# A change to a kernel

A Trainium2 kernel in raw Bass for eight cores. Each change is traced through the code before it is run; then its result is given, and at the end why.

## The inputs

From the reference program:

~~~python
D_MODEL = 2048
BATCH = 4
SEQ = 2048
DEPTH = 1
DEC_BATCH = 128
DEC_SEQ = 4
SSD_WIDTH = D_MODEL
SSD_HEAD_DIM = 64
SSD_HEADS = SSD_WIDTH // SSD_HEAD_DIM
SSD_GROUPS = 4
SSD_STATE = 128
SSD_CONV = 4
SSD_CHUNK = 128
SSD_CONV_DIM = SSD_WIDTH + 2 * SSD_GROUPS * SSD_STATE
CF_WIDTH = D_MODEL
CF_CONV = 31
D_MIX = SSD_WIDTH + CF_WIDTH
IN_PROJ_DIM = SSD_WIDTH + SSD_CONV_DIM + SSD_HEADS + 2 * CF_WIDTH
FFN_DIM = ((8 * D_MODEL // 3 + 127) // 128) * 128
FFN_CONV = 3
EPS = 1e-5
def setup_inputs(seed: int = 0) -> dict:
    key = jax.random.key(seed)
    ks = jax.random.split(key, 28)
    f32 = jnp.float32
    nrm = lambda k, shape, s: jax.random.normal(k, shape, f32) * s
    H = SSD_HEADS
    dt0 = jnp.exp(jax.random.uniform(ks[0], (DEPTH, H), f32, math.log(1e-3), math.log(1e-1)))
    return {
        "x_prompt": nrm(ks[1], (BATCH, SEQ, D_MODEL), 1.0),
        "x_sample": nrm(ks[2], (DEC_BATCH, DEC_SEQ, D_MODEL), 1.0),
        "state_ssm": nrm(ks[3], (DEPTH, DEC_BATCH, H, SSD_HEAD_DIM, SSD_STATE), 0.1),
        "state_ssd_conv": nrm(ks[4], (DEPTH, DEC_BATCH, SSD_CONV - 1, SSD_CONV_DIM), 1.0),
        "state_cf_conv": nrm(ks[5], (DEPTH, DEC_BATCH, CF_CONV - 1, CF_WIDTH), 0.5),
        "state_ffn_conv": nrm(ks[6], (DEPTH, DEC_BATCH, FFN_CONV - 1, 2 * FFN_DIM), 1.0),
        "norm_mix_w": 1.0 + nrm(ks[7], (DEPTH, D_MODEL), 0.02),
        "w_in": nrm(ks[8], (DEPTH, D_MODEL, IN_PROJ_DIM), D_MODEL ** -0.5),
        "ssd_conv_w": nrm(ks[9], (DEPTH, SSD_CONV, SSD_CONV_DIM), SSD_CONV ** -0.5),
        "ssd_conv_b": nrm(ks[10], (DEPTH, SSD_CONV_DIM), 0.02),
        "ssd_dt_bias": dt0 + jnp.log(-jnp.expm1(-dt0)),
        "ssd_a_log": jnp.log(jax.random.uniform(ks[11], (DEPTH, H), f32, 1.0, 16.0)),
        "ssd_d": 1.0 + nrm(ks[12], (DEPTH, H), 0.1),
        "ssd_norm_w": 1.0 + nrm(ks[13], (DEPTH, SSD_WIDTH), 0.02),
        "cf_conv_w": nrm(ks[14], (DEPTH, CF_CONV, CF_WIDTH), CF_CONV ** -0.5),
        "cf_conv_b": nrm(ks[15], (DEPTH, CF_WIDTH), 0.02),
        "cf_ln_w": 1.0 + nrm(ks[16], (DEPTH, CF_WIDTH), 0.02),
        "cf_ln_b": nrm(ks[17], (DEPTH, CF_WIDTH), 0.02),
        "w_out": nrm(ks[18], (DEPTH, D_MIX, D_MODEL), D_MIX ** -0.5),
        "norm_ffn_w": 1.0 + nrm(ks[19], (DEPTH, D_MODEL), 0.02),
        "w_up": nrm(ks[20], (DEPTH, D_MODEL, 2 * FFN_DIM), D_MODEL ** -0.5),
        "ffn_conv_w": nrm(ks[21], (DEPTH, FFN_CONV, 2 * FFN_DIM), FFN_CONV ** -0.5),
        "ffn_conv_b": nrm(ks[22], (DEPTH, 2 * FFN_DIM), 0.02),
        "w_down": nrm(ks[23], (DEPTH, FFN_DIM, D_MODEL), FFN_DIM ** -0.5),
        "norm_final_w": 1.0 + nrm(ks[24], (D_MODEL,), 0.02),
    }
~~~

## The kernel

This version passes the check below. Parts that the changes do not touch are left out, as marked.

~~~python
import numpy as np
import concourse.bass as bass
import concourse.mybir as mybir
from concourse.bass_utils import run_bass_kernel_spmd
F32 = mybir.dt.float32
BF16 = mybir.dt.bfloat16
AF = mybir.ActivationFunctionType
ALU = mybir.AluOpType
D = 2048
NK = 16
H = 32
HP = 64
# ... lines 13 to 18 left out
NSEQ = 16
TS = 64
# ... lines 21 to 23 left out
TM = HALO + 1024 + TS
X0, W0 = 27, 30
NW = TM - W0
NY = TM - HALO
CH = 114
# ... lines 29 to 42 stand in the diff
    def __init__(self, nc, name, by=1):
        self.sem = nc.semaphore(name).__enter__()
        self.by = by
        self.value = 0
        self.after = {}
    def post(self, *keys):
        self.value += self.by
        for key in keys:
            self.after[key] = self.value
        return self.sem, self.by
# ... lines 53 to 57 left out
class Engine:
# ... lines 59 to 61 left out
    def wait_ge(self, signal, key):
        if isinstance(self.h, NoEngine):
            return
        value = signal.after[key]
        if self.past.get(id(signal), 0) < value:
            self.h.wait_ge(signal.sem, value)
            self.past[id(signal)] = value
# ... lines 69 to 71 left out
NORM_TILES = [("p", a, n) for a, n in PREFIX_TILES] + [("m", a, n) for a, n in main_tiles(0)]
XT, WT, YT = main_tiles(X0), main_tiles(W0), main_tiles(HALO)
UNITS = []
# ... lines 75 to 103 left out
def build_program():
    nc = bass.Bass("TRN2", target_bir_lowering=False)
    def dram_in(name, shape):
        return nc.dram_tensor(name, list(shape), F32, kind="ExternalInput").ap()
    def dram_out(name, shape):
        return nc.dram_tensor(name, list(shape), F32, kind="ExternalOutput").ap()
    xT = dram_in("xT", [128, NK, NP + TM])
    w_in = dram_in("w_in", [72, 128, 2048])
    w_dt = dram_in("w_dt", [128, NK * 32])
# ... lines 113 to 123 stand in the diff
    o_pssm = dram_out("o_pssm", [128, D])
    o_sssm = dram_out("o_sssm", [NSEQ, 128, D])
    o_x = dram_out("o_x", [NSX, 128, 51])
# ... lines 127 to 132 stand in the diff
    def pbf(i):
        return pb[i][:].bitcast(BF16)
# ... lines 135 to 139 left out
        def take(self, elements, dt=F32):
            nbytes = elements * (4 if dt is F32 else 2)
            a = self.at
            self.at = a + (nbytes + 3) // 4 * 4
            assert self.at <= self.size, (self.name, self.at, self.size)
            part = self.ap[:, a // 2:(a + nbytes + 1) // 2]
            return part.bitcast(F32) if dt is F32 else part
# ... lines 147 to 155 left out
    RF = Region(arena[:, f0:f0 + n_f // 2], n_f, "F")
    hTm = arena[:, a0:d0].rearrange("p (k t) -> p k t", k=NK)
    hTp = arena[:, b0:b0 + NK * NP].rearrange("p (k t) -> p k t", k=NK)
    mixcf = arena[:, b0:f0].rearrange("p (k t) -> p k t", k=NK)
# ... lines 160 to 162 left out
    x1 = arena[:, 0:2 * NK * NW].bitcast(F32).rearrange("p (k t) -> p k t", k=NK)
    gv = arena[:, b0:b0 + KH * NY].rearrange("p (k t) -> p k t", k=KH)
    xst = [arena[:, d0 + i * 2 * NK * 394:d0 + (i + 1) * 2 * NK * 394].bitcast(F32).rearrange("p (k t) -> p k t", k=NK) for i in range(2)]
# ... lines 166 to 195 stand in the diff
    RF.restart()
    hst = RE.take(2048).rearrange("p (g f) -> p g f", g=NG)
    hst_b = [RE.take(512, BF16) for _ in range(2)]
    decq = RE.take(NSEQ * H).rearrange("p (q h) -> p q h", q=NSEQ)
    ecs = RE.take((NCH + 1) * H).rearrange("p (c h) -> p c h", c=NCH + 1)
# ... lines 201 to 216 left out
    acc = [RW.take(XPRE) for _ in range(2)]
    dtf = work[:, acc_at // 2:acc_at // 2 + 2 * (NP + NW)].bitcast(F32)
    xcp = [RW.take(NP, BF16) for _ in range(2)]
    stx = [RW.take(51) for _ in range(2)]
# ... lines 221 to 227 stand in the diff
    Btok = RW.take(128, BF16)
    yoffs = RW.take(512, BF16)
    h0f = [RW.take(512) for _ in range(NH0)]
    h0b = RW.take(512, BF16)
# ... lines 232 to 238 stand in the diff
    Bm = [RF.take(128, BF16), RE.take(128, BF16)]
    Btoks = RF.take(128, BF16)
    RW.restart()
    RF.restart()
# ... lines 243 to 248 left out
    yg = [RW.take(NW) for _ in range(2)]
    sqz = RW.take(NW)
    lnt = [RW.take(NW), RF.take(NW)]
    RW.restart()
    RF.restart()
# ... lines 254 to 260 stand in the diff
    RW.restart()
    RW.take(1152)
    RW.take(NW)
    pre_f = [RW.take(FPRE, BF16) for _ in range(2)]
# ... lines 265 to 268 left out
    BANK = {}
    def banks(of, keys):
        for i, key in enumerate(keys):
# ... lines 272 to 296 left out
    mm_done = Signal(nc, "mm_done")
    act_wrote = Signal(nc, "act_wrote")
    dve_wrote = Signal(nc, "dve_wrote")
    pool_wrote = Signal(nc, "pool_wrote")
    cm_in = Signal(nc, "cm_in", 16)
    prm_in = Signal(nc, "prm_in", 16)
# ... lines 303 to 309 stand in the diff
    h0_in = [Signal(nc, "h0_in%d" % i, 16) for i in range(NH0)]
    h0_out = [Signal(nc, "h0_out%d" % i, 16) for i in range(NH0)]
    stx_out = [Signal(nc, "stx_out%d" % i, 16) for i in range(2)]
    stc_out = Signal(nc, "stc_out", 16)
    stf_out = [Signal(nc, "stf_out%d" % i, 16) for i in range(2)]
    pssm_out = Signal(nc, "pssm_out", 16)
# ... lines 316 to 322 stand in the diff
        if name in stage_end:
            E.h.drain().then_inc(*stage_end[name].post(key))
        for other in stage_end:
            if other != name:
                E.wait_ge(stage_end[other], key)
        if key == 1:
            for i in range(2):
                E.wait_ge(stx_out[i], ORDER[22 + i])
# ... lines 331 to 336 stand in the diff
        return ap.rearrange("p (q t) -> p q t", t=width)
    def heads(ap, n=8):
# ... lines 339 to 341 left out
    def pe_program(E):
        pe = E.h
        held = {}
        def take(bank, signal, key):
            if bank in held:
                E.wait_ge(*held[bank])
            held[bank] = (signal, key)
        def weights(unit):
            i = UNIT[unit]
            E.wait_ge(w_landed[i % NSLOT], i)
            return wsl[i % NSLOT][:, :].rearrange("p (k c) -> p k c", c=128)
        def gemm(key, n, w, rhs, nk, *more, first=True, last=True):
# ... lines 354 to 356 left out
            x.then_inc(*mm_done.post(key, *more))
        E.wait_ge(dve_wrote, "consts")
        E.wait_ge(wdt_in, 0)
# ... lines 360 to 366 left out
        def dt_tile(j):
            kind, a, n = NORM_TILES[j]
# ... lines 369 to 476 left out
        def piece(what, g, c=None):
# ... lines 478 to 500 left out
            elif what == "sm":
                n_ = g * NSEQ + c
                if c == 0:
                    take(3, dve_wrote, ("yoffs", g, NCH))
                    E.wait_ge(pool_wrote, ("Cm", g))
                E.wait_ge(act_wrote, ("h0b", n_))
                pe.matmul(pb[3][0:TS, :], lhsT=Cm[:, c, :], rhs=h0b, start=(c == 0), stop=(c == NSEQ - 1)).then_inc(*mm_done.post(("syoff", n_)))
                E.wait_ge(pool_wrote, ("Bm", n_))
# ... lines 509 to 514 left out
        def point():
            for at in left:
                for p in at:
# ... lines 518 to 536 stand in the diff
                last = t == 2
                take(BANK[("cg", s, t)], act_wrote, ("sg", s, t))
                gemm(("cg", s, t), n, wg, lambda k: hTm[:, k, c0:c0 + n], NK, *([("w", UNIT[("in", 56 + s, 0, 16)])] if last else []))
                point()
                take(BANK[("ca", s, t)], dve_wrote, ("u", s, t))
# ... lines 542 to 554 stand in the diff
                key = ("z", i, t)
                take(BANK[key], act_wrote, key)
                more = ([("w", UNIT[("in", i, 0, 16)])] if t == 2 else []) + ([END2] if i == 0 and t == 0 else [])
                gemm(key, n, w, lambda k: hTm[:, k, c0:c0 + n], NK, *more)
            if i == 6:
                for t, (c0, n) in enumerate(WT):
                    w0 = c0 - W0
                    take(4 + 2 * (t % 2), dve_wrote, ("lnm", t))
                    E.wait_ge(pool_wrote, ("lns", NK - 1))
# ... lines 564 to 572 left out
        for o in range(NK):
            w1, w2 = weights(("out", o, 16, 16)), weights(("out", o, 0, 16))
            for t, (c0, n) in enumerate(WT):
                a = c0 - W0
                take(BANK[("oc", o, t)], dve_wrote, ("x1", o, t))
                if o == 0 and t == 0:
                    E.wait_ge(act_wrote, ("lnout", NK - 1))
# ... lines 580 to 621 left out
    def act_program(E):
# ... lines 623 to 630 left out
        for j, (kind, a, n) in enumerate(NORM_TILES):
# ... lines 632 to 648 left out
        def dt_exps():
            for name, bank, out, n in (("wpre", 6, wpre, NPC), ("ecs", 4, ecs, NCH), ("wdec", 5, wdec, NCH), ("decC", 7, decC, NCH)):
                rows = 128 if name in ("wpre", "decC") else CH
# ... lines 652 to 666 left out
        for n_, s in enumerate(ORDER):
            w3, bias = pssd[:, s, 3:4], pssd[:, s, 4:5]
# ... lines 669 to 688 left out
            for t, (c0, n) in enumerate(XT):
# ... lines 690 to 693 left out
                else:
                    np_ = n - TS
# ... lines 696 to 719 left out
        def item_1(g, c, rows):
# ... lines 721 to 726 left out
            act.copy(out=Btok[0:rows, :], in_=pbf(7)[0:rows, 512:640]).then_inc(*act_wrote.post(("Btok", g, c)))
        def piece(what, g, c=None):
            if what == "s0":
                E.wait_ge(dve_wrote, ("xws", g))
                act.copy(out=Btoks[0:TS, :], in_=pbf(7)[0:TS, 512:640]).then_inc(*act_wrote.post(("Btoks", g)))
            elif what == "p1":
                if c == 0:
                    act.copy(out=hst_b[0], in_=hst[:, g, :]).then_inc(*act_wrote.post(("hstb", g, 0)))
                item_1(g, c, CH)
            elif what == "p2":
                if c < NCH - 1:
                    E.wait_ge(dve_wrote, ("hst", g, c))
                    act.copy(out=hst_b[(c + 1) % 2], in_=hst[:, g, :]).then_inc(*act_wrote.post(("hstb", g, c + 1)))
            elif what == "s1":
                item_1(g, NCH, TS)
            elif what == "ml":
# ... lines 743 to 746 left out
                act.copy(out=h0b, in_=h0f[n_ % NH0]).then_inc(*act_wrote.post(("h0b", n_)))
        left = iter(PIECES)
        def point():
            for at in left:
                for p in at:
# ... lines 752 to 762 stand in the diff
                n_ = 3 * s + t
                if n_ >= 2:
                    E.wait_ge(dve_wrote, ("u", (n_ - 2) // 3, (n_ - 2) % 3))
                act.activation(out=sg[n_ % 2][:, 0:n], in_=pb[BANK[("cg", s, t)]][:, 0:n], func=AF.Tanh, scale=0.5).then_inc(*act_wrote.post(("sg", s, t)))
                point()
# ... lines 768 to 777 stand in the diff
                E.wait_ge(dve_wrote, ("yg", i - 1))
            for t, (c0, n) in enumerate(WT):
                E.wait_ge(mm_done, ("z", i, t))
                act.activation(out=zs[:, c0 - W0:c0 - W0 + n], in_=pb[BANK[("z", i, t)]][:, 0:n], func=AF.Silu).then_inc(*act_wrote.post(("z", i, t)))
            if i < 6:
# ... lines 783 to 788 stand in the diff
                E.wait_ge(pool_wrote, ("ysum", i - 1))
            act.activation(out=sqz, in_=yg[i % 2], func=AF.Square).then_inc(*act_wrote.post(("sqz", i)))
            act.activation(out=xcx[:, i, :], in_=yg[i % 2], func=AF.Identity, scale=pn[:, i, 2:3]).then_inc(*act_wrote.post(("yw", i)))
            if i == 6:
                for t, (c0, n) in enumerate(WT):
                    E.wait_ge(dve_wrote, ("lnv", t))
                    act.activation(out=lacc_q[:, c0 - W0:c0 - W0 + n], in_=lacc_q[:, c0 - W0:c0 - W0 + n], func=AF.Sqrt, bias=epsb[:, 0:1], scale=1.0).then_inc(*act_wrote.post(("lnsd", t)))
# ... lines 796 to 802 stand in the diff
                E.wait_ge(mm_done, (name, t))
                b = 5 + t if name == "ys" else (1, 3, 5)[t]
                act.activation(out=acc_[:, c0 - shift:c0 - shift + n], in_=pb[b][:, 0:n], func=AF.Sqrt, scale=1.0 / D, bias=epsb[:, 0:1]).then_inc(*act_wrote.post((name, t)))
        root("ys", rstdy, WT, W0)
        for o in range(NK):
            E.wait_ge(dve_wrote, ("x1", o, 2))
            if o > 0:
                E.wait_ge(pool_wrote, ("x1sum", o - 1))
# ... lines 811 to 814 left out
        for hf, (k0, k1) in enumerate(FHALF):
            for s in range(k0, k1):
                for w_ in range(2):
# ... lines 818 to 821 left out
                    for t, (c0, n) in enumerate(WT):
                        b, p0 = BANK[("up", st, t)], c0 - W0
                        E.wait_ge(mm_done, ("up", st, t))
                        if t < 2:
                            act.copy(out=pre_f[pi][:, p0:p0 + n], in_=pb[b][:, 0:n]).then_inc(*act_wrote.post(("up", st, t)))
                        else:
                            np_ = n - TS
# ... lines 829 to 831 left out
                            act.copy(out=seqs(stf[pi][:, 0:32], 2), in_=seqs(pb[b][:, np_:n], 4)[:, :, 2:4]).then_inc(*act_wrote.post(("up", st, t)))
                    E.wait_ge(act_wrote, ("up", st, 2))
                    E.wait_ge(pool_wrote, ("hf", n_))
                    if w_ == 1 and n_ >= 2:
                        E.wait_ge(dve_wrote, ("gv", s - 1))
                    act.activation(out=acc_f[w_][:, 0:FLEN], in_=pre_f[pi][:, 2:FPRE], func=AF.Identity, scale=pffn[:, st, 2:3], bias=pffn[:, st, 3:4]).then_inc(*act_wrote.post(("tap_f", n_)))
                    if w_ == 1:
# ... lines 839 to 841 left out
                        act.activation(out=sgl[:, 0:FLEN], in_=acc_f[0][:, 0:FLEN], func=AF.Silu).then_inc(*act_wrote.post(("sgl", s)))
                        E.wait_ge(act_wrote, ("sgl", s))
                    n_ += 1
            for o in range(NK):
# ... lines 846 to 848 left out
                if o > 0:
                    E.wait_ge(pool_wrote, ("x2sum", o - 1))
                act.activation(out=sq5[:, 0:NY], in_=x1[:, o, 2:NW], func=AF.Square).then_inc(*act_wrote.post(("sq5", o)))
        root("n3", rstd2, YT, HALO)
    def dve_program(E):
        dve = E.h
        E.wait_ge(cm_in, 0)
# ... lines 856 to 862 stand in the diff
        E.wait_ge(act_wrote, "A")
        dve.tensor_scalar(out=A_bc, in0=A_bc, scalar1=-1.0, scalar2=None, op0=ALU.mult).then_inc(*dve_wrote.post("A"))
        for j, (kind, a, n) in enumerate(NORM_TILES):
# ... lines 866 to 873 left out
        def dt_tables():
# ... lines 875 to 885 left out
            dve.tensor_tensor(out=dA_p, in0=dt_p, in1=A_bc.unsqueeze(1).to_broadcast([128, NPC, H]), op=ALU.mult).then_inc(*dve_wrote.post("dA_p"))
# ... lines 887 to 963 left out
        def piece(what, g, c=None):
# ... lines 965 to 970 left out
            elif what == "p2":
# ... lines 972 to 974 left out
                E.wait_ge(pool_wrote, ("hst", g, c))
# ... lines 976 to 980 left out
            elif what == "sm":
                n_ = g * NSEQ + c
                E.wait_ge(mm_done, ("sst", n_))
                E.wait_ge(pool_wrote, ("h0d", n_))
# ... lines 985 to 988 left out
            elif what == "s3":
                y_out_(g, NCH, TS, slice(NCH * CH, NW), 5)
        left = iter(PIECES)
        def point():
            for at in left:
# ... lines 994 to 1006 stand in the diff
                sig = sg[n_ % 2]
                E.wait_ge(act_wrote, ("sg", s, t))
# ... lines 1009 to 1032 stand in the diff
            for p in at:
                piece(*p)
        stage_over(E, "dve", 2, END2)
        for i in range(NK):
# ... lines 1037 to 1048 left out
            if i == 6:
                for t, (c0, n) in enumerate(WT):
# ... lines 1051 to 1053 left out
                    dve.tensor_scalar(out=mean, in0=pb[4 + 2 * (t % 2)][:, 0:n], scalar1=1.0 / D, scalar2=None, op0=ALU.mult).then_inc(*dve_wrote.post(("lnm", t)))
# ... lines 1055 to 1072 left out
        for t, (c0, n) in enumerate(WT):
# ... lines 1074 to 1090 left out
        for t, (c0, n) in enumerate(WT):
# ... lines 1092 to 1122 left out
        for t, (c0, n) in enumerate(YT):
# ... lines 1124 to 1132 left out
    def pool_program(E):
        pool = E.h
        nxt = [0]
        def loads(upto):
            while nxt[0] < min(upto, len(UNITS)):
                i = nxt[0]
                nxt[0] += 1
                kind, s, k0, nk = UNITS[i]
# ... lines 1141 to 1157 left out
        def build_R(g, c):
            rows = TS if c == NCH else CH
# ... lines 1160 to 1164 left out
        def piece(what, g, c=None):
# ... lines 1166 to 1172 left out
            elif what == "s0":
# ... lines 1174 to 1177 left out
                x.then_inc(*pool_wrote.post(("Cm", g)))
# ... lines 1179 to 1182 left out
            elif what == "ml":
# ... lines 1184 to 1188 left out
                pool.tensor_scalar(out=Bm[c % 2][0:TS, :], in0=Btoks[0:TS, :], scalar1=sel_f[:, c:c + 1], scalar2=None, op0=ALU.mult).then_inc(*pool_wrote.post(("Bm", n_)))
                E.wait_ge(act_wrote, ("h0b", n_))
                pool.tensor_tensor(out=heads(h0f[n_ % NH0]), in0=heads(h0f[n_ % NH0]), in1=decq[:, c, 8 * g:8 * g + 8].unsqueeze(2).to_broadcast([128, 8, HP]), op=ALU.mult).then_inc(*pool_wrote.post(("h0d", n_)))
        left = iter(PIECES)
        def point():
            for at in left:
                for p in at:
# ... lines 1196 to 1214 stand in the diff
        stage_over(E, "pool", 2, END2)
        for i in range(NK):
# ... lines 1217 to 1222 stand in the diff
                        E.wait_ge(pool_wrote, ("lns", s - 1))
                        pool.tensor_tensor(out=lacc_s, in0=lacc_s, in1=mixcf[:, s, :], op=ALU.add).then_inc(*pool_wrote.post(("lns", s)))
            E.wait_ge(act_wrote, ("sqz", i))
            if i == 0:
                pool.tensor_copy(out=rstdy, in_=sqz).then_inc(*pool_wrote.post(("ysum", i)))
            else:
                E.wait_ge(pool_wrote, ("ysum", i - 1))
                pool.tensor_tensor(out=rstdy, in0=rstdy, in1=sqz, op=ALU.add).then_inc(*pool_wrote.post(("ysum", i)))
        stage_over(E, "pool", 3, END3)
        first = UNIT[("out", 0, 16, 16)]
        for o in range(NK):
            loads(first + 2 * o + NSLOT)
            E.wait_ge(act_wrote, ("sq2", o))
            if o == 0:
                pool.tensor_copy(out=rstd2, in_=sq2).then_inc(*pool_wrote.post(("x1sum", o)))
            else:
                E.wait_ge(pool_wrote, ("x1sum", o - 1))
                pool.tensor_tensor(out=rstd2, in0=rstd2, in1=sq2, op=ALU.add).then_inc(*pool_wrote.post(("x1sum", o)))
        loads(first + 2 * NK + NSLOT)
        stage_over(E, "pool", 4, END4)
        pool.dma_start(out=hist_f.rearrange("p s f -> p (s f)"), in_=st_f).then_inc(*histf_in.post(0))
        E.wait_ge(histf_in, 0)
# ... lines 1245 to 1263 left out
    def sp_program(E):
        sp = E.h
        def x_tile(j):
            kind, a, n = NORM_TILES[j]
# ... lines 1268 to 1272 left out
        sp.dma_start(out=cm[:, :], in_=c_m).then_inc(*cm_in.post(0))
        x_tile(0)
        sp.dma_start(out=prm[:, :], in_=prm_d).then_inc(*prm_in.post(0))
        for j in range(1, 6):
            x_tile(j)
        sp.dma_start(out=o_cf_old, in_=st_cf_old).then_inc(*old_out.post(0))
        for n_, s in enumerate(ORDER):
            E.wait_ge(act_wrote, ("xm", s, 2))
            sp.dma_start(out=o_x[s], in_=stx[n_ % 2]).then_inc(*stx_out[n_ % 2].post(s))
        def h0_load(n_):
            if n_ < len(H0S):
# ... lines 1284 to 1286 left out
                sp.dma_start(out=h0f[n_ % NH0], in_=st_ssm[q, :, g * 512:(g + 1) * 512]).then_inc(*h0_in[n_ % NH0].post(n_))
# ... lines 1288 to 1291 left out
        def piece(what, g, c=None):
            if what == "p2" and c == NCH - 1:
                E.wait_ge(dve_wrote, ("hst", g, c))
                sp.dma_start(out=o_pssm[:, g * 512:(g + 1) * 512], in_=hst[:, g, :]).then_inc(*pssm_out.post(g))
            elif what == "sm":
                n_ = g * NSEQ + c
                E.wait_ge(dve_wrote, ("h1", n_))
                sp.dma_start(out=o_sssm[c, :, g * 512:(g + 1) * 512], in_=h0f[n_ % NH0]).then_inc(*h0_out[n_ % NH0].post(n_))
                h0_load(n_ + NH0)
        left = iter(PIECES)
        def point():
            for at in left:
# ... lines 1304 to 1320 stand in the diff
            if o > 1:
                E.wait_ge(dve_wrote, ("x1", o - 2, 2))
            sp.dma_start(out=xr[o % 2], in_=xT[:, o, NP + W0:NP + TM]).then_inc(*xr_in[o % 2].post(o))
        n_ = 0
        for hf, (k0, k1) in enumerate(FHALF):
            for s in range(k0, k1):
                for w_ in range(2):
                    st = w_ * NKF + s
                    E.wait_ge(act_wrote, ("up", st, 2))
                    sp.dma_start(out=o_f[st], in_=stf[n_ % 2]).then_inc(*stf_out[n_ % 2].post(n_))
                    n_ += 1
        for t, (c0, n) in enumerate(YT):
# ... lines 1333 to 1338 stand in the diff
        E.wait_ge(stc_out, NK - 1)
        for i in range(2):
# ... lines 1341 to 1352 left out
def lay(a):
    return np.ascontiguousarray(np.asarray(a, dtype=np.float32))
def strips(w):
    w = lay(w)
    k, c = w.shape
    return lay(w.reshape(k // 128, 128, c // 128, 128).transpose(2, 1, 0, 3).reshape(c // 128, 128, k))
def by_feature(a):
    a = lay(a)
    r, c = a.shape
# ... lines 1362 to 1368 stand in the diff
    j = np.arange(TS)
    same = (j[:, None] // 4) == (j[None, :] // 4)
# ... lines 1371 to 1377 stand in the diff
    return {
        "w_in": strips(gemm),
        "w_dt": lay(w[:, C_DT:C_DT + 32].reshape(NK, 128, 32).transpose(1, 0, 2).reshape(128, NK * 32)),
        "w_out": strips(inputs["w_out"][0]),
# ... lines 1382 to 1387 stand in the diff
    b, half = core // 2, core % 2
    x = lay(inputs["x_prompt"][b])
    cols = np.zeros((NP + TM, D), np.float32)
    cols[NP + HALO:NP + HALO + 1024] = x[half * 1024:half * 1024 + 1024]
    if half:
# ... lines 1393 to 1421 stand in the diff
def rows_of(a):
    a = lay(a)
    return a.transpose(2, 0, 1).reshape(a.shape[2], -1)
def kernel(**inputs):
# ... lines 1426 to 1447 left out
    return tuple(np.ascontiguousarray(a) for a in (y_prompt, y_sample, p_ssm, p_ssdc, p_cfc, p_ffc, s_ssm, s_ssdc, s_cfc, s_ffc))
~~~

## The check

Each version is built for the chip and then run in the instruction-level simulator with its race detector on. The run must end, and the outputs must be finite and agree with the reference within bounds. A version can fail by a data race, a semaphore race, a deadlock, NaN or inf, wrong values, a read of memory that it has not written, or a refusal by the build. The simulator fills memory that was never written with NaN and refuses most reads of bytes that still belong to an earlier tile.

## Change 1, to the kernel above

~~~diff
--- before.py
+++ after.py
@@ -29,14 +29,20 @@
 NCH = 9
 PC = 128
 NPC = 8
-MB = (0, 394, 757, 1120)
+MB = (0, 392, 760, 1120)
 PB = (0, 342, 683, 1024)
 XPRE = 1029 + 7 * NSEQ
 FPRE = 1026 + 6 * NSEQ
 XLEN, FLEN = XPRE - 3, FPRE - 2
 KH = 22
 FHALF = ((0, KH), (KH, NKF))
-NSLOT = 5
+NSLOT = 4
+PH = 8
+MP = 132
+MU = MP + NSEQ
+MS = 1 + MP + 5 * NSEQ
+MO = 209
+MV = 129 + NSEQ
 NH0 = 3
 ORDER = list(range(16, 24)) + list(range(16))
 class Signal:
@@ -113,11 +119,12 @@
     w_out = dram_in("w_out", [16, 128, 4096])
     w_up = dram_in("w_up", [86, 128, 2048])
     w_down = dram_in("w_down", [16, 128, NKF * 128])
-    prm_d = dram_in("prm", [128, 1125])
-    c_m = dram_in("c_m", [128, 528])
+    prm_d = dram_in("prm", [128, 741])
+    c_m = dram_in("c_m", [128, 544])
+    w_cf = dram_in("w_cf", [NK, 128, 320])
     st_ssm = dram_in("st_ssm", [NSEQ, 128, D])
     st_x = dram_in("st_x", [128, NSX * 48])
-    st_cf = dram_in("st_cf", [NK, 128, NSEQ * 34])
+    st_cf = dram_in("st_cf", [NK, 128, PH * NSEQ * 5])
     st_cf_old = dram_in("st_cf_old", [NSEQ, 26, D])
     st_f = dram_in("st_f", [128, 86 * 32])
     o_y = dram_out("o_y", [128, NK, NY])
@@ -127,6 +134,8 @@
     o_cf = dram_out("o_cf", [NK, 128, 94])
     o_cf_old = dram_out("o_cf_old", [NSEQ, 26, D])
     o_f = dram_out("o_f", [86, 128, 34])
+    d_u = [nc.dram_tensor("d_u%d" % i, [PH * 128, MU], BF16, kind="Internal").ap() for i in range(2)]
+    d_v = [nc.dram_tensor("d_v%d" % i, [PH * 128, MV], BF16, kind="Internal").ap() for i in range(2)]
     def sb(name, shape, dt=F32):
         return nc.sbuf_tensor(name, list(shape), dt).__enter__()
     pb = [nc.psum_tensor("pb%d" % i, [128, 512], F32).__enter__() for i in range(8)]
@@ -166,30 +175,31 @@
     def xc(s):
         return xcx[:, s, :] if s < 16 else xcbc[:, s - 16, :]
     wsl = [sb("wsl%d" % i, [128, 2048], BF16) for i in range(NSLOT)]
-    cm = sb("cm", [128, 528])
-    cmb = sb("cmb", [128, 512], BF16)
+    cm = sb("cm", [128, 544])
+    cmb = sb("cmb", [128, 528], BF16)
     ones_f = sb("ones_f", [128, 128])
     ones_b = sb("ones_b", [128, 128], BF16)
-    prm = sb("prm_s", [128, 1125])
+    prm = sb("prm_s", [128, 741])
     epsb = sb("epsb", [128, 1])
     decC = sb("decC", [128, NCH, H])
     dAh = sb("dAh", [128, NCH + 1, H], BF16)
     dAl = sb("dAl", [128, NCH + 1, H], BF16)
-    n_w = 28928
+    n_w = 33944
     work = sb("work", [128, n_w // 2], BF16)
     RW = Region(work[:, :], n_w, "W")
     ident_f, U_f, L_f = cm[:, 0:128], cm[:, 128:256], cm[:, 256:384]
     Us_f, Ls_f, sel_f = cm[0:TS, 384:448], cm[0:TS, 448:512], cm[0:TS, 512:528]
     ident_b, U_b, L_b = cmb[:, 0:128], cmb[:, 128:256], cmb[:, 256:384]
-    Us_b, Ls_b = cmb[0:TS, 384:448], cmb[0:TS, 448:512]
+    Us_b, Ls_b, same_b = cmb[0:TS, 384:448], cmb[0:TS, 448:512], cmb[:, 512:528]
     pn = prm[:, 0:48].rearrange("p (k a) -> p k a", k=NK)
     pssd = prm[:, 48:168].rearrange("p (k a) -> p k a", k=NSX)
-    pcf = prm[:, 168:712].rearrange("p (k a) -> p k a", k=NK)
-    pffn = prm[:, 712:1056].rearrange("p (k a) -> p k a", k=86)
-    nfin = prm[:, 1056:1072]
-    Dfm = prm[:, 1072:1088]
-    msk0, msk1, flg, dtb = prm[:, 1088:1089], prm[:, 1089:1090], prm[:, 1090:1091], prm[:, 1091:1092]
-    A_bc = prm[:, 1092:1124]
+    pcf = prm[:, 168:200].rearrange("p (k a) -> p k a", k=NK)
+    pcb = prm[:, 200:328].rearrange("p (k g) -> p k g", k=NK)
+    pffn = prm[:, 328:672].rearrange("p (k a) -> p k a", k=86)
+    nfin = prm[:, 672:688]
+    Dfm = prm[:, 688:704]
+    msk0, msk1, flg, dtb = prm[:, 704:705], prm[:, 705:706], prm[:, 706:707], prm[:, 707:708]
+    A_bc = prm[:, 708:740]
     sq0 = RE.take(NK * 394, BF16).rearrange("p (k t) -> p k t", k=NK)
     rst0 = [RF.take(394) for _ in range(2)]
     RE.restart()
@@ -221,7 +231,9 @@
     RW.restart()
     RF.restart()
     sg = [RW.take(394) for _ in range(2)]
-    diag = RW.take(31 * 128, BF16).rearrange("p (i c) -> p i c", i=31)
+    band = RW.take(320 * 16, BF16).rearrange("p (j c) -> p j c", j=320)
+    wband = RW.take(320, BF16)
+    vph = RW.take(PH * MV, BF16).rearrange("p (g m) -> p g m", g=8)
     Rb = [RW.take(8 * CH, BF16) for _ in range(2)]
     xdt = RW.take(512, BF16)
     xw = RW.take(512, BF16)
@@ -232,7 +244,9 @@
     Cm = RW.take(NSEQ * TS, BF16).rearrange("p (q t) -> p q t", q=NSEQ)
     stc = RW.take(94)
     xws = RW.take(512, BF16)
-    u = [RF.take(1056 + 34 * NSEQ, BF16) for _ in range(2)]
+    uph = RF.take(PH * MU, BF16).rearrange("p (h m) -> p h m", h=PH)
+    ush = RF.take(8 * MS, BF16).rearrange("p (g m) -> p g m", g=8)
+    unew = RF.take(8 * NSEQ, BF16).rearrange("p (g q) -> p g q", g=8)
     Ex = RF.take(8 * CH)
     CBm = RF.take(CH)
     MTb = RF.take(8 * CH, BF16)
@@ -254,7 +268,7 @@
     RW.take(1152)
     rstd2 = RW.take(NW)
     sq2 = RW.take(NW)
-    tmp4 = [RW.take(364) for _ in range(3)]
+    tmp4 = [RW.take(368) for _ in range(3)]
     xr = [RF.take(NW) for _ in range(2)]
     RW.restart()
     sgl = RW.take(FPRE)
@@ -303,7 +317,13 @@
     wdt_in = Signal(nc, "wdt_in", 16)
     histx_in = Signal(nc, "histx_in", 16)
     histf_in = Signal(nc, "histf_in", 16)
-    hist_in = [Signal(nc, "hist_in%d" % i, 16) for i in range(2)]
+    hist_in = Signal(nc, "hist_in", 16)
+    wband_in = Signal(nc, "wband_in", 16)
+    uph_out = Signal(nc, "uph_out", 16)
+    ush_in = Signal(nc, "ush_in", 16)
+    unew_in = Signal(nc, "unew_in", 16)
+    vph_out = Signal(nc, "vph_out", 16)
+    cf_in = Signal(nc, "cf_in", 16)
     w_landed = [Signal(nc, "w_in%d" % i, 16) for i in range(NSLOT)]
     x_in = [[Signal(nc, "x_in%d_%d" % (i, q), 16) for q in range(4)] for i in range(2)]
     xr_in = [Signal(nc, "xr_in%d" % i, 16) for i in range(2)]
@@ -316,7 +336,7 @@
     old_out = Signal(nc, "old_out", 16)
     y_out = Signal(nc, "y_out", 16)
     stage_end = {e: Signal(nc, "stage_end_" + e) for e in ("act", "dve", "pool")}
-    signals = [mm_done, act_wrote, dve_wrote, pool_wrote, cm_in, prm_in, wdt_in, histx_in, histf_in, *hist_in, *w_landed, *x_in[0], *x_in[1], *xr_in,
+    signals = [mm_done, act_wrote, dve_wrote, pool_wrote, cm_in, prm_in, wdt_in, histx_in, histf_in, hist_in, wband_in, uph_out, ush_in, unew_in, vph_out, cf_in, *w_landed, *x_in[0], *x_in[1], *xr_in,
                *h0_in, *h0_out, *stx_out, stc_out, *stf_out, pssm_out, old_out, y_out, *stage_end.values()]
     def stage_over(E, name, key, last_mm):
         E.wait_ge(mm_done, last_mm)
@@ -331,6 +351,7 @@
         if key == 2:
             E.wait_ge(pssm_out, NG - 1)
             E.wait_ge(stc_out, NK - 1)
+            E.wait_ge(vph_out, NK - 1)
             for i in range(NH0):
                 E.wait_ge(h0_out[i], H0_LAST[i])
     def seqs(ap, width):
@@ -518,19 +539,19 @@
                     piece(*p)
                 break
         def conv(s):
-            E.wait_ge(dve_wrote, ("diag", s))
+            E.wait_ge(dve_wrote, ("band", s))
+            E.wait_ge(ush_in, s)
+            E.wait_ge(pool_wrote, ("unew", s))
             for t in range(4):
                 key = ("cc", s, t)
                 take(BANK[key], act_wrote, key)
-                for i in range(31):
-                    if t < 3:
-                        rhs, n = u[s % 2][:, t * 342 + i:t * 342 + i + 342], 342
-                    else:
-                        rhs, n = seqs(u[s % 2][:, 1056:], 34)[:, :, i:i + 4], TS
-                    out = pb[BANK[key]][:, 0:n] if t < 3 else seqs(pb[BANK[key]][:, 0:n], 4)
-                    x = pe.matmul(out, lhsT=diag[:, i, :], rhs=rhs, start=(i == 0), stop=(i == 30))
+                for g in range(2 * t, 2 * t + 2):
+                    o = (g % 2) * MO
+                    for d in range(5):
+                        x = pe.matmul(pb[BANK[key]][:, o:o + MO], lhsT=band[:, (5 * g + d) * 8:(5 * g + d) * 8 + 8, :].rearrange("p h c -> p (h c)"), rhs=ush[:, g, 4 - d:4 - d + MO], start=(d == 0), stop=(d == 4))
                 x.then_inc(*mm_done.post(key))
-                point()
+                if s < NK - 1:
+                    point()
         for s in range(NK):
             wg, wa = weights(("in", 56 + s, 0, 16)), weights(("in", 40 + s, 0, 16))
             for t, (c0, n) in enumerate(main_tiles(0)):
@@ -542,13 +563,11 @@
                 gemm(("ca", s, t), n, wa, lambda k: hTm[:, k, c0:c0 + n], NK, *([("w", UNIT[("in", 40 + s, 0, 16)])] if last else []))
                 point()
             if s > 0:
-                E.wait_ge(dve_wrote, ("u", s - 1, 2))
                 conv(s - 1)
-        E.wait_ge(dve_wrote, ("u", NK - 1, 2))
-        conv(NK - 1)
         for at in left:
             for p in at:
                 piece(*p)
+        conv(NK - 1)
         for i in range(NK):
             w = weights(("in", i, 0, 16))
             for t, (c0, n) in enumerate(WT):
@@ -752,11 +771,18 @@
                     piece(*p)
                 break
         def conv(s):
+            if s > 0:
+                E.wait_ge(vph_out, s - 1)
             for t in range(4):
                 E.wait_ge(mm_done, ("cc", s, t))
-                n, c0 = (342, t * 342) if t < 3 else (TS, 1026)
-                act.activation(out=mixcf[:, s, c0:c0 + n], in_=pb[BANK[("cc", s, t)]][:, 0:n], func=AF.Identity, bias=pcf[:, s, 31:32], scale=1.0).then_inc(*act_wrote.post(("cc", s, t)))
-                point()
+                b = pb[BANK[("cc", s, t)]]
+                for g in range(2 * t, 2 * t + 2):
+                    o = (g % 2) * MO
+                    act.activation(out=vph[:, g, 0:129], in_=b[:, o:o + 129], func=AF.Identity, bias=pcb[:, s, g:g + 1], scale=1.0)
+                    x = act.activation(out=vph[:, g, 129:MV].unsqueeze(2), in_=seqs(b[:, o + 133:o + 213], 5)[:, :, 0:1], func=AF.Identity, bias=pcb[:, s, g:g + 1], scale=1.0)
+                x.then_inc(*act_wrote.post(("cc", s, t)))
+                if s < NK - 1:
+                    point()
         for s in range(NK):
             for t, (c0, n) in enumerate(main_tiles(0)):
                 E.wait_ge(mm_done, ("cg", s, t))
@@ -768,10 +794,10 @@
                 point()
             if s > 0:
                 conv(s - 1)
-        conv(NK - 1)
         for at in left:
             for p in at:
                 piece(*p)
+        conv(NK - 1)
         stage_over(E, "act", 2, END2)
         for i in range(NK):
             if i > 0:
@@ -783,6 +809,7 @@
                 for s in range(3 * i, min(3 * i + 3, NK)):
                     if s > 0:
                         E.wait_ge(dve_wrote, ("lnq", s - 1))
+                    E.wait_ge(cf_in, s)
                     act.activation(out=lsq, in_=mixcf[:, s, :], func=AF.Square).then_inc(*act_wrote.post(("lsq", s)))
             E.wait_ge(dve_wrote, ("yg", i))
             if i > 0:
@@ -796,7 +823,11 @@
             if i > 7:
                 for s in (2 * (i - 8), 2 * (i - 8) + 1):
                     E.wait_ge(dve_wrote, ("lnx", s))
-                    act.activation(out=mixcf[:, s, :], in_=lnt[s % 2], func=AF.Silu, scale=pcf[:, s, 32:33], bias=pcf[:, s, 33:34]).then_inc(*act_wrote.post(("lnout", s)))
+                    for out, in_ in ((mixcf[:, s, 0:2], lnt[s % 2][:, 0:2]),
+                                     (mixcf[:, s, 2:1026].rearrange("p (m h) -> p h m", h=PH), lnt[s % 2][:, 2:1026].rearrange("p (h m) -> p h m", h=PH)),
+                                     (mixcf[:, s, 1026:NW].rearrange("p (q h) -> p h q", h=4), lnt[s % 2][:, 1026:NW].rearrange("p (h q) -> p h q", h=4))):
+                        x = act.activation(out=out, in_=in_, func=AF.Silu, scale=pcf[:, s, 0:1], bias=pcf[:, s, 1:2])
+                    x.then_inc(*act_wrote.post(("lnout", s)))
         stage_over(E, "act", 3, END3)
         def root(name, acc_, tiles, shift):
             for t, (c0, n) in enumerate(tiles):
@@ -856,7 +887,8 @@
         dve.memset(epsb[:], EPS)
         dve.memset(ones_f[:], 1.0)
         dve.memset(ones_b[:], 1.0)
-        dve.tensor_copy(out=cmb[:, :], in_=cm[:, 0:512]).then_inc(*dve_wrote.post("consts"))
+        dve.tensor_copy(out=cmb[:, 0:512], in_=cm[:, 0:512])
+        dve.tensor_copy(out=same_b, in_=cm[:, 528:544]).then_inc(*dve_wrote.post("consts"))
         for i in range(2):
             x = dve.memset(pre_p[i][:, 0:3], 0.0)
         x.then_inc(*dve_wrote.post("zeros"))
@@ -994,13 +1026,17 @@
                 for p in at:
                     piece(*p)
                 break
-        def build_diag(s):
+        def build_band(s):
+            E.wait_ge(wband_in, s)
             if s > 0:
                 E.wait_ge(mm_done, ("cc", s - 1, 3))
-            dve.tensor_tensor(out=diag, in0=ident_b.unsqueeze(1).to_broadcast([128, 31, 128]), in1=pcf[:, s, 0:31].unsqueeze(2).to_broadcast([128, 31, 128]), op=ALU.mult).then_inc(*dve_wrote.post(("diag", s)))
+            dve.tensor_tensor(out=band, in0=same_b.unsqueeze(1).to_broadcast([128, 320, 16]), in1=wband.unsqueeze(2).to_broadcast([128, 320, 16]), op=ALU.mult).then_inc(*dve_wrote.post(("band", s)))
+        dve.memset(uph.rearrange("p h m -> p (h m)"), 0.0)
+        dve.memset(ush[:, :, 0:1], 0.0).then_inc(*dve_wrote.post("ush0"))
+        E.wait_ge(dve_wrote, "ush0")
         for s in range(NK):
             if s > 0:
-                build_diag(s - 1)
+                build_band(s - 1)
             for t, (c0, n) in enumerate(main_tiles(0)):
                 point()
                 n_ = 3 * s + t
@@ -1009,24 +1045,24 @@
                 dve.tensor_scalar(out=sig[:, 0:n], in0=sig[:, 0:n], scalar1=0.5, scalar2=0.5, op0=ALU.mult, op1=ALU.add).then_inc(*dve_wrote.post(("sig", s, t)))
                 E.wait_ge(dve_wrote, ("sig", s, t))
                 E.wait_ge(mm_done, ("ca", s, t))
-                if t == 0 and s > 1:
-                    E.wait_ge(mm_done, ("cc", s - 2, 3))
+                if t == 0 and s > 0:
+                    E.wait_ge(uph_out, s - 1)
                 a = pb[BANK[("ca", s, t)]]
+                m0 = c0 // PH
                 if t < 2:
-                    dve.tensor_tensor(out=u[s % 2][:, c0:c0 + n], in0=a[:, 0:n], in1=sig[:, 0:n], op=ALU.mult).then_inc(*dve_wrote.post(("u", s, t)))
+                    dve.tensor_tensor(out=uph.rearrange("p h m -> p m h")[:, m0:m0 + n // PH, :], in0=seqs(a[:, 0:n], PH), in1=seqs(sig[:, 0:n], PH), op=ALU.mult).then_inc(*dve_wrote.post(("u", s, t)))
                 else:
                     np_ = n - TS
-                    E.wait_ge(hist_in[s % 2], s)
                     if s > 0:
                         E.wait_ge(stc_out, s - 1)
-                    dve.tensor_tensor(out=u[s % 2][:, c0:c0 + np_], in0=a[:, 0:np_], in1=sig[:, 0:np_], op=ALU.mult)
-                    dve.tensor_tensor(out=seqs(u[s % 2][:, 1056:], 34)[:, :, 30:34], in0=seqs(a[:, np_:n], 4), in1=seqs(sig[:, np_:n], 4), op=ALU.mult)
+                    dve.tensor_tensor(out=uph.rearrange("p h m -> p m h")[:, m0:MP, :], in0=seqs(a[:, 0:np_], PH), in1=seqs(sig[:, 0:np_], PH), op=ALU.mult)
+                    dve.tensor_tensor(out=uph[:, 4:8, MP:MU].rearrange("p h q -> p q h"), in0=seqs(a[:, np_:n], 4), in1=seqs(sig[:, np_:n], 4), op=ALU.mult)
                     dve.tensor_tensor(out=stc, in0=a[:, np_ - 30:n], in1=sig[:, np_ - 30:n], op=ALU.mult).then_inc(*dve_wrote.post(("u", s, t)))
                 point()
             if s > 0:
                 for t in range(4):
                     point()
-        build_diag(NK - 1)
+        build_band(NK - 1)
         for t in range(4):
             point()
         for at in left:
@@ -1196,19 +1232,33 @@
                     piece(*p)
                 break
         build_R(0, 0)
+        def band_load(s):
+            if s > 0:
+                E.wait_ge(dve_wrote, ("band", s - 1))
+            pool.dma_start(out=wband, in_=w_cf[s]).then_inc(*wband_in.post(s))
+        def hist_load(s):
+            if s > 0:
+                E.wait_ge(mm_done, ("cc", s - 1, 3))
+            pool.dma_start(out=ush[:, :, 1 + MP:MS], in_=st_cf[s].rearrange("p (g x) -> p g x", g=8)).then_inc(*hist_in.post(s))
+        def new_tokens(s):
+            E.wait_ge(hist_in, s)
+            E.wait_ge(unew_in, s)
+            pool.tensor_copy(out=ush[64:128, :, 1 + MP:MS].rearrange("p g (q w) -> p g q w", w=5)[:, :, :, 4], in_=unew[64:128, :, :]).then_inc(*pool_wrote.post(("unew", s)))
+        band_load(0)
         for s in range(NK):
-            if s > 1:
-                E.wait_ge(mm_done, ("cc", s - 2, 3))
-            pool.dma_start(out=u[s % 2][:, 1056:], in_=st_cf[s]).then_inc(*hist_in[s % 2].post(s))
+            if s > 0:
+                hist_load(s - 1)
+                band_load(s)
             loads(24 + 2 * s + NSLOT)
-            for t in range(6):
+            for t in range(4):
                 point()
             if s > 0:
-                for t in range(4):
-                    point()
+                new_tokens(s - 1)
+            for t in range(2 if s == 0 else 6):
+                point()
         loads(24 + 2 * NK + NSLOT)
-        for t in range(4):
-            point()
+        hist_load(NK - 1)
+        new_tokens(NK - 1)
         for at in left:
             for p in at:
                 piece(*p)
@@ -1217,6 +1267,7 @@
             loads(56 + i + NSLOT)
             if i < 6:
                 for s in range(3 * i, min(3 * i + 3, NK)):
+                    E.wait_ge(cf_in, s)
                     if s == 0:
                         pool.tensor_copy(out=lacc_s, in_=mixcf[:, 0, :]).then_inc(*pool_wrote.post(("lns", 0)))
                     else:
@@ -1304,17 +1355,59 @@
                 for p in at:
                     piece(*p)
                 break
+        def u_write(s):
+            if s > 1:
+                E.wait_ge(ush_in, s - 2)
+                E.wait_ge(unew_in, s - 2)
+            sp.dma_start(out=d_u[s % 2].rearrange("(h p) m -> p h m", p=128), in_=uph).then_inc(*uph_out.post(s))
+        def u_read(s):
+            E.wait_ge(uph_out, s)
+            if s > 0:
+                E.wait_ge(mm_done, ("cc", s - 1, 3))
+                E.wait_ge(pool_wrote, ("unew", s - 1))
+            else:
+                E.wait_ge(dve_wrote, "ush0")
+            blocks = d_u[s % 2].rearrange("(q g) m -> q g m", g=8)
+            sp.dma_start(out=ush[:, :, 1:1 + MP], in_=blocks[:, :, 0:MP]).then_inc(*ush_in.post(s))
+            sp.dma_start(out=unew[64:128, :, :], in_=blocks[64:128, :, MP:MU]).then_inc(*unew_in.post(s))
+        def v_write(s):
+            if s > 1:
+                E.wait_ge(cf_in, s - 2)
+            E.wait_ge(act_wrote, ("cc", s, 3))
+            sp.dma_start(out=d_v[s % 2].rearrange("(q g) m -> q g m", g=8), in_=vph).then_inc(*vph_out.post(s))
+        def v_read(s):
+            E.wait_ge(vph_out, s)
+            if s > 0:
+                E.wait_ge(cf_in, s - 1)
+            rows = d_v[s % 2].rearrange("(h p) m -> p h m", p=128)
+            sp.dma_start(out=mixcf[:, s, 2:1026].rearrange("p (h m) -> p h m", h=PH), in_=rows[:, :, 1:129]).then_inc(*cf_in.post())
+            sp.dma_start(out=mixcf[:, s, 0:2].unsqueeze(2), in_=rows[:, 6:8, 0:1]).then_inc(*cf_in.post())
+            sp.dma_start(out=mixcf[:, s, 1026:NW].rearrange("p (h q) -> p h q", h=4), in_=rows[:, 4:8, 129:MV]).then_inc(*cf_in.post(s))
         for s in range(NK):
-            for t in range(6):
-                point()
+            point()
+            point()
+            if s > 0:
+                u_read(s - 1)
+            point()
+            point()
+            if s > 1:
+                v_read(s - 2)
+            point()
+            point()
             E.wait_ge(dve_wrote, ("u", s, 2))
             sp.dma_start(out=o_cf[s], in_=stc).then_inc(*stc_out.post(s))
+            u_write(s)
             if s > 0:
                 for t in range(4):
                     point()
+                v_write(s - 1)
+        u_read(NK - 1)
+        v_read(NK - 2)
         for at in left:
             for p in at:
                 piece(*p)
+        v_write(NK - 1)
+        v_read(NK - 1)
         for e in stage_end:
             E.wait_ge(stage_end[e], 3)
         for o in range(NK):
@@ -1333,6 +1426,7 @@
             for q in range(4):
                 E.wait_ge(dve_wrote, ("yf", t, q))
                 sp.dma_start(out=o_y[:, 4 * q:4 * q + 4, c0 - HALO:c0 - HALO + n], in_=x1[:, 4 * q:4 * q + 4, c0 - W0:c0 - W0 + n]).then_inc(*y_out.post((t, q)))
+        E.wait_ge(cf_in, NK - 1)
         E.wait_ge(y_out, (2, 3))
         E.wait_ge(old_out, 0)
         E.wait_ge(pssm_out, NG - 1)
@@ -1362,7 +1456,7 @@
     return lay(a.reshape(r, c // 128, 128).transpose(2, 1, 0))
 def make_masks():
     i = np.arange(128)
-    m = np.zeros((128, 528), np.float32)
+    m = np.zeros((128, 544), np.float32)
     m[:, 0:128] = np.eye(128)
     m[:, 128:256] = i[:, None] <= i[None, :]
     m[:, 256:384] = i[:, None] > i[None, :]
@@ -1371,7 +1465,14 @@
     m[0:TS, 384:448] = same & (j[:, None] <= j[None, :])
     m[0:TS, 448:512] = same & (j[:, None] > j[None, :])
     m[0:TS, 512:528] = (j[:, None] // 4) == np.arange(NSEQ)[None, :]
+    m[:, 528:544] = (i[:, None] % 16) == np.arange(16)[None, :]
     return m
+def band_weights(w):
+    w = lay(w)[::-1].T.reshape(NK, 16, 8, 31)
+    out = np.zeros((NK, PH, 16, 8, 40), np.float32)
+    for h in range(PH):
+        out[:, h, :, :, h:h + 31] = w[:, :, :, 0:min(31, 40 - h)]
+    return lay(out.reshape(NK, 128, 320))
 def shared_inputs(inputs):
     w = lay(inputs["w_in"][0])
     gemm = np.concatenate([w[:, :C_DT], w[:, C_CFA:]], axis=1)
@@ -1382,6 +1483,7 @@
         "w_up": strips(inputs["w_up"][0]),
         "w_down": strips(inputs["w_down"][0]),
         "c_m": make_masks(),
+        "w_cf": band_weights(inputs["cf_conv_w"][0]),
     }
 def core_inputs(inputs, core):
     s0 = core * NSEQ
@@ -1393,29 +1495,31 @@
         cols[2:NP] = x[0:1022]
         cols[NP:NP + HALO] = x[1024 - HALO:1024]
     cols[NP + HALO + 1024:] = lay(inputs["x_sample"][s0:s0 + NSEQ]).reshape(TS, D)
-    prm = np.zeros((128, 1125), np.float32)
+    prm = np.zeros((128, 741), np.float32)
     prm[:, 0:48] = by_feature(np.stack([inputs["norm_mix_w"][0], inputs["norm_ffn_w"][0], inputs["ssd_norm_w"][0]])).reshape(128, -1)
     prm[:, 48:168] = by_feature(np.concatenate([inputs["ssd_conv_w"][0], inputs["ssd_conv_b"]], axis=0)).reshape(128, -1)
-    prm[:, 168:712] = by_feature(np.concatenate([inputs["cf_conv_w"][0], inputs["cf_conv_b"], inputs["cf_ln_w"], inputs["cf_ln_b"]], axis=0)).reshape(128, -1)
-    prm[:, 712:1056] = by_feature(np.concatenate([inputs["ffn_conv_w"][0], inputs["ffn_conv_b"]], axis=0)).reshape(128, -1)
-    prm[:, 1056:1072] = lay(inputs["norm_final_w"]).reshape(NK, 128).T
-    prm[:, 1072:1088] = np.repeat(lay(inputs["ssd_d"][0]), HP).reshape(NK, 128).T
-    prm[:, 1088] = 1.0
-    prm[0:2, 1088] = 0.0
-    prm[:, 1089] = 1.0
-    prm[0:2, 1089] = half
-    prm[:, 1090] = half
-    prm[0:H, 1091] = lay(inputs["ssd_dt_bias"][0])
-    prm[:, 1092:1124] = lay(inputs["ssd_a_log"][0])[None, :]
+    prm[:, 168:200] = by_feature(np.concatenate([inputs["cf_ln_w"], inputs["cf_ln_b"]], axis=0)).reshape(128, -1)
+    prm[:, 200:328] = np.tile(lay(inputs["cf_conv_b"]).reshape(NK, 16, 8).transpose(1, 0, 2), (PH, 1, 1)).reshape(128, -1)
+    prm[:, 328:672] = by_feature(np.concatenate([inputs["ffn_conv_w"][0], inputs["ffn_conv_b"]], axis=0)).reshape(128, -1)
+    prm[:, 672:688] = lay(inputs["norm_final_w"]).reshape(NK, 128).T
+    prm[:, 688:704] = np.repeat(lay(inputs["ssd_d"][0]), HP).reshape(NK, 128).T
+    prm[:, 704] = 1.0
+    prm[0:2, 704] = 0.0
+    prm[:, 705] = 1.0
+    prm[0:2, 705] = half
+    prm[:, 706] = half
+    prm[0:H, 707] = lay(inputs["ssd_dt_bias"][0])
+    prm[:, 708:740] = lay(inputs["ssd_a_log"][0])[None, :]
     cf = lay(inputs["state_cf_conv"][0, s0:s0 + NSEQ])
-    cfp = np.zeros((NSEQ, 34, D), np.float32)
-    cfp[:, 0:30] = cf
+    cfp = np.zeros((NSEQ, 5 * PH, D), np.float32)
+    cfp[:, 6:36] = cf
+    cfp = cfp.reshape(NSEQ, 5, PH, NK, 16, 8).transpose(3, 2, 4, 5, 0, 1).reshape(NK, 128, 8 * NSEQ * 5)
     return {
         "xT": lay(cols.T.reshape(NK, 128, NP + TM).transpose(1, 0, 2)),
         "prm": prm,
         "st_ssm": lay(lay(inputs["state_ssm"][0, s0:s0 + NSEQ]).reshape(NSEQ, D, 128).transpose(0, 2, 1)),
         "st_x": by_feature(lay(inputs["state_ssd_conv"][0, s0:s0 + NSEQ]).reshape(NSEQ * 3, XBC)).reshape(128, -1),
-        "st_cf": lay(by_feature(cfp.reshape(NSEQ * 34, D)).transpose(1, 0, 2)),
+        "st_cf": lay(cfp),
         "st_cf_old": lay(cf[:, 4:30]),
         "st_f": by_feature(lay(inputs["state_ffn_conv"][0, s0:s0 + NSEQ]).reshape(NSEQ * 2, 2 * FFN)).reshape(128, -1),
     }
~~~

### Trace

1. The hunks in order.
   - Constants: `MB` becomes (0, 392, 760, 1120), `NSLOT` 4, new `PH`, `MP`=132, `MU`=148, `MS`=213, `MO`=209, `MV`=145.
   - DRAM: `prm` shrinks, `c_m` widens, `w_cf` is new, `st_cf` is re-laid, `d_u`/`d_v` are scratch pairs.
   - SBUF: `cm`, `cmb`, `prm`, `n_w`=33944; `diag` becomes `band`, `wband`, `vph`; `u` becomes `uph`, `ush`, `unew`; `tmp4` grows.
   - Signals: six single ones replace `hist_in[2]` or are new; `stage_over` gains `vph_out`.
   - PE `conv`: 40 matmuls with 128-wide band weights; the last conv moves behind the pieces. ACT: bias goes to `vph`, and `lnout` permutes.
   - DVE: `build_band`, memsets, phase-split `u`. Pool: `band_load`, `hist_load`, `new_tokens`. SP: four DMA helpers.
   - Host: masks, `band_weights`, prm offsets, `st_cf` layout.

2. Space. `Region.take` asserts, so RW is summed in bytes: sg 3152, band 10240, wband 640, vph 2320, Rb 3648, xdt and xw 2048, Btok 256, yoffs 1024, h0f 6144, h0b 1024, Cm 2048, stc 376, xws 1024. That is 33944, exactly `n_w`. In RF, 6400 bytes of `u` become 2368+3408+256=6032. Outside, work +5016, cm +64, cmb +32, wsl -4096, prm -1536: a net fall.

3. Tiles. `main_tiles(0)` gives 392, 368, 360; WT gives 362, 368, 360, so `tmp4` at 368 holds the widest. Phase blocks: 392/8=49, 368/8=46, and 760/8=95 plus 296/8=37 ends at 132=`MP`. All tiles fit one bank. Temporaries in lines 243-248 are not visible.

4. Is the convolution index right? Partition h*16+c holds phase h of channel 8c+g. `out[:, h, :, :, h:h+31]` puts lag e-h at e=8d+j, so input block m feeds output block m+d, phase j. The rhs column k+4-d is block k+3-d, because column 0 is block -1. Hence output k is block k+3: k=0 gives times 24..31, of which phases 6 and 7 are times 30 and 31; k=1..128 give 32..1055. `rows[:, 6:8, 0:1]` and `rows[:, :, 1:129]` match. For sequence q the last block is 132+5q+4, so k=133+5q, up to 208, inside 209. `seqs(b[:, o + 133:o + 213], 5)[:, :, 0:1]` picks those, and the largest rhs end is 213=`MS`. The mapping is right.

5. Host layouts. History occupies 6..35 of 40 slots, so new tokens are block 4, phases 4..7, which are partitions 64..127. `blocks[64:128, :, MP:MU]` and `new_tokens` use exactly those. `pcb` tiles (c,k,g) over phases, matching `pcb[:, s, g]`. `same_b` is p%16==c, and (5g+d)*8+j equals g*40+8d+j. The prm columns end at 740 under 741 and agree with every slice.

6. PSUM. Each cc bank receives two finished groups at columns 0..208 and 209..417. The second `start` clears the bank's written-bits, but the first group has already stopped; the PSUM page of the Trainium skill says bits are cleared and not data. ACT waits for the key on the last matmul of both.

7. Unwritten bytes? `ush` column 0 comes from a memset, 1..132 from `u_read`, 133..212 from `hist_load`, all partitions. Phases 0..3 of `uph`'s token columns are zeroed once and never overwritten. `vph` is filled 0..128 and 129..144. `mixcf` row gets 0:2, 2:1026 and 1026:1090. Nothing is left bare.

8. Reuse of `uph` and `d_u`. DVE at (s,0) waits `uph_out` s-1 before overwriting. `u_write(s)` waits `ush_in` and `unew_in` s-2 for the same DRAM slot, and `u(s,2)` for the data. `u_read(s)` waits `uph_out` s, cc (s-1,3) and `unew` s-1. For s=0 it waits `ush0`, which also places SP after DVE's earlier stage. Closed.

9. History columns. `hist_load(s)` waits cc (s-1,3); `new_tokens(s)` waits `hist_in` and `unew_in` before writing over partitions 64..127; PE waits `unew` s, which follows `hist_in`. `wband` is reloaded only after `("band", s-1)`, and `band` rewritten only after cc (s-1,3). Both Pool DMAs cast to bf16, which the DMA page of the Trainium skill ties to GpSimd, and GpSimd issues them.

10. `vph`, `d_v` and `mixcf`. ACT waits `vph_out` s-1; `v_write(s)` waits `cf_in` s-2 and cc (s,3); `v_read(s)` waits `vph_out` s. Can `cf_in` be met by the wrong DMA? Three copies share it, but each wait asks for 48(s+1), the full count, and the next trio starts only after `cf_in` s-1. No partial count is awaited. Readers: ACT's Square and Pool's sum both wait `cf_in` s; the printed PE waits on the last `lns` put later users behind. A write to `mixcf` by SP follows ACT's cc, hence ACT's stage 1 end.

11. Are other semaphores single-flight? `uph_out` s follows DVE's wait on s-1; `ush_in` and `unew_in` follow PE's and Pool's consumption; `vph_out` follows ACT's wait. Yes.

12. Deadlock, first trips. Pool s=1: `hist_load(0)`, `band_load(1)` waiting band 0; DVE starts s=1 with `build_band(0)`, fed by the load before the loop. SP issues `u_read(0)` after two points; Pool asks for it after four; PE asks for `unew` 0 after six. Middle, s=7: `hist_load(6)` needs cc (5,3), done in PE's trip 6 ahead of its last point, and `v_read(5)` needs `vph_out` 5, issued at the end of SP's trip 6. Pool has 4+6 points, SP 2+2+2+4, matching PE's ten.

13. Last trip. `u_read(15)` and `new_tokens(15)` precede the remaining pieces and need only cc (14,3). PE and ACT run conv(15) after the pieces; SP's `v_write(15)` likewise. DVE still takes four points after `build_band(15)`, but these only draw the same remaining pieces in order. No cycle appears.

14. `NSLOT`=4: in trip s loads stop at unit 24+2s+3, whose slot is freed by unit 24+2s-1 of the previous trip. The out pairs likewise: first+2o+3 needs first+2o-1. The FFN loads are left out.

15. Stage boundary. `vph` sits under stage 3's RW tiles, and `stage_over` 2 now waits `vph_out` 15. `uph`, `ush` and `unew` are covered through PE's conv(15) before `END2`. `lnout` un-permutes 2:1026 from (h m) to (m h) and the tail from (h q) to (q h), out of `lnt`, posted on the last piece.

16. Forecast: no fault remains in the printed lines. The riskiest access is SP's write of `mixcf` by three copies on one semaphore, closed by `E.wait_ge(cf_in, s)` on ACT and Pool at the full count. Residual risk lies in unseen temporaries and in builder rules on small DMA patterns. A pass is expected.

Verdict before the run: it passes the check (chance of passing: 80 in 100).

### Result

The version was refused by the build.

~~~text
ValueError: Your last dimension for d_v0 ap.ap=[[145, 128], [18560, 2]] isn't contiguous! This results in O(n) DMAs for 1 element each. Fix or silence with `dma_start(..., allow_slow_non_contiguous=True)` or `with nc.allow_non_contiguous_dma(reason=...)`, which add [1, 1] padding
  line 1531, in kernel: nc = build_program()
  line 1445, in build_program: program(Engine(handle))
  line 1394, in sp_program: v_read(s - 2)
  line 1384, in v_read: sp.dma_start(out=mixcf[:, s, 0:2].unsqueeze(2), in_=rows[:, 6:8, 0:1]).then_inc(*cf_in.post())
~~~

## Trying a fix

The message refuses the copy in `v_read` whose source is `rows[:, 6:8, 0:1]` of `d_v0`. Block 0 of phases 6 and 7 has one element per row of `MV` = 145. With the dimension of size one gone, the pattern is [[145, 128], [18560, 2]], where 18560 = 128*145 is the step from one phase to the next. The last dimension therefore steps 18560 elements and is not contiguous. Change 1 added this copy; step 4 checked its mapping, not its runs. The build stops at `v_read(s - 2)`, first reached with row 0. A repair needs runs of at least two adjacent elements on both sides, with columns 0 and 1 of `mixcf` still right. Columns 0:2 of phases 6 and 7 can be copied in turn to 0:2 and 1:3, each spare element being overwritten by the next copy after a wait. The other printed new copies keep unit-step runs of 16 or more elements.

~~~diff
--- before.py
+++ after.py
@@ -1381,6 +1381,9 @@
                 E.wait_ge(cf_in, s - 1)
             rows = d_v[s % 2].rearrange("(h p) m -> p h m", p=128)
+            sp.dma_start(out=mixcf[:, s, 0:2], in_=rows[:, 6, 0:2]).then_inc(*cf_in.post(("first", s)))
+            E.wait_ge(cf_in, ("first", s))
+            sp.dma_start(out=mixcf[:, s, 1:3], in_=rows[:, 7, 0:2]).then_inc(*cf_in.post(("second", s)))
+            E.wait_ge(cf_in, ("second", s))
             sp.dma_start(out=mixcf[:, s, 2:1026].rearrange("p (h m) -> p h m", h=PH), in_=rows[:, :, 1:129]).then_inc(*cf_in.post())
-            sp.dma_start(out=mixcf[:, s, 0:2].unsqueeze(2), in_=rows[:, 6:8, 0:1]).then_inc(*cf_in.post())
             sp.dma_start(out=mixcf[:, s, 1026:NW].rearrange("p (h q) -> p h q", h=4), in_=rows[:, 4:8, 129:MV]).then_inc(*cf_in.post(s))
         for s in range(NK):
~~~

Both small copies now move two adjacent elements on each side. The waits order the overlapping writes, and the 2:1026 copy rewrites column 2 last. A row now adds 64 to `cf_in`, 1024 over sixteen rows; readers still wait for the last key, and each partial count is awaited with nothing later in flight. Space is unchanged and the new waits depend only on issued copies. The remaining risk is a race or value fault that the refusal hid. Chance of passing: 72 in 100.

The patched version failed with a data race.

~~~text
RaceCondition: Serialization hazard (Pool instruction with Q7 core 4 reading SBUF partitions 64-79 then Pool instruction with Q7 core 0 reading SBUF partitions 64-79): the earlier instruction is Pool instruction #98 and engine Pool is only synchronized with Pool instructions through #96 when the current instruction issues; two Q7 cores both reading, or both writing, the same 16 SBUF partitions at the same time can corrupt data and hang the Pool engine (seen on trn2 hardware). Make the Pool engine wait for the earlier instruction's completion before it issues the current one.
Earlier instruction:
I-22306 :  PL TensorTensor out=[dt.float32@work_set+6344:[[8486, 128], [1, 512]]] in=[dt.float32@work_set+6344:[[8486, 128], [1, 512]], dt.float32@arena_set+2688:[[38128, 128], [1, 8], [0, 64]]] op=AluOpType.mult  update:S[pool_wrote]++1
Current instruction:
[cut]
~~~

### A second try, on top of the first

The run shows the refusal gone; a fault that it hid now shows. The message's earlier instruction is a TensorTensor on `work` at float element 6344, byte 25376. In RW, `h0f` starts at byte 23328 and each buffer has 2048 bytes, so this is `h0f[1]`, scaled by `pool_wrote` key `("h0d", n_)`. Over 128 partitions its core 4 reads 64-79. The current instruction is cut, but core 0 on partitions 64-79 fits `new_tokens`, whose operands `ush[64:128]` and `unew[64:128]` start at 64. Change 1 added it with waits on `hist_in` and `unew_in` only, while Pool knows itself done through #96, not #98. The next full-height operation has the mirrored hazard. Pool must be idle before the copy and wait for it afterwards. As the last earlier post varies with `point()`, a drain with its own key serves at every call.

~~~diff
--- before.py
+++ after.py
@@ -1244,5 +1244,8 @@
             E.wait_ge(hist_in, s)
             E.wait_ge(unew_in, s)
+            E.h.drain().then_inc(*pool_wrote.post(("idle", s)))
+            E.wait_ge(pool_wrote, ("idle", s))
             pool.tensor_copy(out=ush[64:128, :, 1 + MP:MS].rearrange("p g (q w) -> p g q w", w=5)[:, :, :, 4], in_=unew[64:128, :, :]).then_inc(*pool_wrote.post(("unew", s)))
+            E.wait_ge(pool_wrote, ("unew", s))
         band_load(0)
         for s in range(NK):
~~~

The drain posts only when all earlier Pool work is finished, and the wait holds the copy behind it; the second wait holds every later Pool instruction behind the copy. Both waits need only Pool's own earlier work, so no cycle is added, and `pool_wrote` gains 32 counts through keys. `stage_over` already uses a drain with an increment in this way. Later faults in stage 2 or the un-permutation may still show. Chance of passing: 77 in 100.

The patched version passed the check.

The run confirms that both faults are gone for the check; the patched version was not run on a chip. It cures them: runs of two elements replace single ones, and Pool finishes earlier work before `new_tokens`. The current instruction is cut from the message, so that it is `new_tokens` rests on its start partition and on this run. "A repair needs runs of at least two adjacent elements" is too strict: the message also offers `allow_slow_non_contiguous=True`, which keeps the single-element copies. "`pool_wrote` gains 32 counts" should be 16. "Pool must be idle" is too strong: the conflicting instructions must be complete. The drain gives up Pool overlap, and the second wait was not tested alone. Moving the copy to DVE, with its waits redone, is another idea that no run tried.

## Why change 1 failed

Unless the DMA carries one of the allowances that the message names, the builder here refuses a strided last dimension such as this one. The printed pattern shows that the source's dimension of size 1 no longer counted. Before the change, the convolution's history arrived as one contiguous row per partition and its result went to `mixcf` straight from ACT, so no phase had to be gathered from DRAM.

The second rule concerns the Q7 cores. In a Pool compute instruction they are counted from the operand's start partition, so a copy over `64:128` gives partitions to other cores than a copy over all 128. The Trainium skill's GPSIMD page states that consecutive Pool instructions are not a barrier between the cores: each starts the next instruction when its own share is done. Queue order therefore does not keep two cores off the same 16 partitions, even when the instructions touch different bytes. The Pool instructions printed for this stage before the change start at partition 0, which gives each core the same partitions every time.

On a chip. The build refuses this version, so no program exists and nothing reaches a chip.

The trace in hindsight. The false verdict is in step 16, which says that no fault remains in the printed lines. Two gaps lie behind it. Step 10 examined the "three copies" of `v_read` for their ordering and their count on `cf_in`, and did not ask whether the builder would accept each DMA. Step 4 quoted `rows[:, 6:8, 0:1]` but checked only which times it picks. The printed code was enough to find the pattern, though the rule that refuses it is known here from the message. The destination's `.unsqueeze(2)` was a further sign.

Step 9 followed the data into and out of `new_tokens` and did not compare it with its neighbours in Pool's queue. The slice `64:128` beside `h0f` operations over 128 partitions showed the second fault, which the refused build hid.

Step 16 named "builder rules on small DMA patterns" as residual risk without testing a copy. Two smaller slips did not matter to the result. Step 1 counts six single signals, but the diff has seven: `hist_in`, `wband_in`, `uph_out`, `ush_in`, `unew_in`, `vph_out` and `cf_in`. Step 13 says that `u_read(15)` and `new_tokens(15)` need only cc (14,3), but they also wait on DMA counts, and `u_read(15)` on `unew` 14. The byte sums of step 2, the wait count of step 10 and the point counts of step 12 hold on recount.

To carry over. When a change adds a DMA, write out each operand's step and count, drop size-1 dimensions, and if the innermost remaining step is not 1, check whether the builder wants the DMA marked to allow it. When it adds a Pool instruction with another start partition than its neighbours, check for a completion wait before it and after it.
